# A change to a kernel

A Trainium2 kernel in raw Bass. Each change is traced through the code before it is run; then its result is given, and at the end why.

## The inputs

From the reference program:

~~~python
D_MODEL = 1024
BATCH = 1
SEQ = 256
DEPTH = 2
HEAD_DIM = 64
ROPE_THETA = 10000.0
A_HEADS = 8
A_CONFIGS = ((128, 1), (512, 4), (2048, 16))
B_HEADS = 8
B_KV_HEADS = 2
B_WINDOW = 128
C_HEADS = 8
IDX_HEADS = 8
IDX_DIM = 64
TOPK_MAX = 256
QUERY_BLOCK = 128
BAND_BLOCK = 128
D_FF = 2816
LN_EPS = 1e-5
DN_ALPHA = (2 * DEPTH) ** 0.25
DN_BETA = (8 * DEPTH) ** -0.25
A_W = A_HEADS * HEAD_DIM
B_QW = B_HEADS * HEAD_DIM
B_KW = B_KV_HEADS * HEAD_DIM
C_W = C_HEADS * HEAD_DIM
IN_SIZES = (A_W, A_W, A_W,
            B_QW, B_KW, B_KW,
            C_W, HEAD_DIM, HEAD_DIM,
            IDX_HEADS * IDX_DIM, IDX_DIM, IDX_HEADS,
            D_MODEL, D_MODEL, D_MODEL)
D_IN = sum(IN_SIZES)
D_ATTN = D_MODEL // 2
ATTN_HEADS = D_ATTN // HEAD_DIM
Q_BLOCK = 128
D_CONV = D_MODEL // 4
CONV_K = 3
D_POOL = D_MODEL // 4
POOL_WINDOWS = (2, 4, 8, 16)
POOL_GROUPS = len(POOL_WINDOWS)
POOL_GROUP_DIM = D_POOL // POOL_GROUPS
POOL_OUT_DIM = D_MODEL // POOL_GROUPS
def setup_inputs(seed=0):
    out = dict(first_inputs(seed))
    for name, value in second_inputs(seed + 1).items():
        if name != "x":
            out[name + "_2"] = value
    return out
def setup_inputs(seed=0):
    import zlib
    import numpy as np
    out = dict(_drawn_inputs(seed))
    spreads = {}
    factors = {'sink_b': 8.0, 'q_norm_g_2': 8.0, 'k_norm_g_2': 8.0, 'norm_ffn_g_2': 2.988}
    for name, (base, spread) in spreads.items():
        noise = np.random.default_rng([zlib.crc32(name.encode()), seed]).standard_normal(out[name].shape)
        drawn = base * np.exp(spread * noise) if base else spread * noise
        out[name] = __import__('jax').numpy.asarray(drawn.astype(out[name].dtype))
    for name, factor in factors.items():
        out[name] = (out[name] * factor).astype(out[name].dtype)
    return out
~~~

## The kernel

This version passes the check below. Parts that the changes do not touch are left out, as marked.

~~~python
from contextlib import ExitStack
import numpy as np
import concourse.bass as bass
from concourse import mybir
F32 = mybir.dt.float32
F32R = mybir.dt.float32r
I32 = mybir.dt.int32
ALU = mybir.AluOpType
ACT = mybir.ActivationFunctionType
AX = mybir.AxisListType.X
P = 128
SEQ, DM, LAYERS = 256, 1024, 2
TT = SEQ // P
KT = DM // P
HD = 64
HEADS = 8
DFF = 2816
PANEL = 512
FJ = DFF // 256
RING = 3
CH = 2048
# ... lines 22 to 24 left out
LAG = 16
# ... lines 26 to 32 left out
CHUNKS = {"ffn": 3 * FJ, "mix1": 36, "mix2": 30}
BASE = [sum(CHUNKS[kind] for kind in PHASES[:ph]) for ph in range(len(PHASES) + 1)]
G = [base // RING for base in BASE]
FFNS = [ph for ph, kind in enumerate(PHASES) if kind == "ffn"]
# ... lines 37 to 41 left out
def two_pi_parts():
    rest, parts = 2 * np.pi, []
    for _ in range(4):
        step = 2.0 ** (np.floor(np.log2(rest)) - 7)
        part = np.floor(rest / step) * step
# ... lines 47 to 49 left out
def shape_constants():
# ... lines 51 to 59 left out
    inv = 10000.0 ** (-np.arange(0, HD, 2) / HD)
    wide = np.concatenate(
        [np.eye(P), np.broadcast_to(np.concatenate([inv, inv]), (P, HD)), mask_a, mask_b, causal, up_to], 1)
    pool = np.zeros((P, 2, SEQ))
    for ch in range(2):
        for half in range(2):
            w = (2, 4, 8, 16)[2 * ch + half]
            pool[64 * half:64 * half + 64, ch] = 1.0 / np.minimum(np.arange(SEQ) + 1.0, w)
    return {"c_wide": wide.astype(np.float32), "c_pool": pool.astype(np.float32)}
def build_program(nc, d, out):
    with ExitStack() as ctx:
        def sem(name):
            return ctx.enter_context(nc.semaphore(name))
        def sb(name, shape, dt=F32, scope=ctx):
# ... lines 74 to 88 stand in the diff
        mask_a, mask_b, causal, up_to = (wide[:, P + HD + i * SEQ:P + HD + (i + 1) * SEQ] for i in range(4))
        cos = sb("cos", [P, TT, HD])
        sin = sb("sin", [P, TT, HD])
        stats = sb("stats", [P, TT, 2, 6])
        mean_var = sb("mean_var", [P, TT, 2])
        var_eps = sb("var_eps", [P, TT, 16])
        rstd = sb("rstd", [P, TT, 16])
        sum_sq = sb("sum_sq", [P, TT, 2])
        qk_var = sb("qk_var", [P, 2, TT, HEADS])
        qk_rstd = sb("qk_rstd", [P, 2, TT, HEADS])
        minus_half = sb("minus_half", [P, 16])
        with ExitStack() as ff:
# ... lines 101 to 110 stand in the diff
            turns = sb("turns", [P, TT, HD], scope=ff)
            hn = sb("hn", [P, TT, DM], scope=ff)
            mix_gain = sb("mix_gain", [P, DM], scope=ff)
        with ExitStack() as mx:
            q_raw = sb("q_raw", [P, TT, PANEL], scope=mx)
            rope_out = sb("rope_out", [P, TT, PANEL], scope=mx)
            S_sb = sb("S_sb", [P, 6, PANEL], scope=mx)
            merged = S_sb[:, 0:4, :].rearrange("p (t n) c -> p t (n c)", t=TT)
            misc = sb("misc", [P, TT, MISC_W], scope=mx)
            gates = sb("gates", [P, TT, 3 * DM], scope=mx)
            qi_T = sb("qi_T", [P, 4, SEQ], scope=mx)
            qc_T = sb("qc_T", [P, 4, SEQ], scope=mx)
            kx_T = sb("kx_T", [P, 4, SEQ], scope=mx)
            va = sb("va", [P, TT, 512], scope=mx)
            pT = sb("pT", [P, CH], scope=mx)
            bias_c = sb("bias_c", [P, TT, SEQ], scope=mx)
            max8 = sb("max8", [P, TT, 8], scope=mx)
            nmax = sb("nmax", [P, TT, 3, HEADS], scope=mx)
            rsum = sb("rsum", [P, TT, 3, HEADS], scope=mx)
            rinv = sb("rinv", [P, TT, HEADS], scope=mx)
            sink = sb("sink", [P, HEADS], scope=mx)
# ... lines 132 to 160 stand in the diff
        u_pad = misc[:].rearrange("p t c -> p (t c)")[:, 0:2 * (LAG + SEQ)].rearrange("p (c s) -> p c s", c=2)
        kx_flat = kx_T[:].rearrange("p a b -> p (a b)")
        run_a = kx_flat[:, 0:2 * (LAG + SEQ)].rearrange("p (c s) -> p c s", c=2)
        neg_cT = kx_flat[:, 2 * (LAG + SEQ):2 * (LAG + SEQ) + SEQ]
        window_d = bias_c
        logf_wide = pT[:, 0:2 * P].rearrange("p (t c) -> p t c", t=TT)
        relu = pT[:, 0:1024].rearrange("p (b c) -> p b c", b=2)
        qa_T = qi_T
        addend = [tmp[:], pT[:, 0:PANEL]]
        o_tile = [S_sb[:, 0, :], S_sb[:, 1, :]]
# ... lines 171 to 178 left out
        raw_loaded = [sem(f"raw_loaded{i}") for i in range(RING)]
        misc_loaded = [sem(f"misc_loaded{i}") for i in range(2)]
        hi_done = sem("hi_done")
        lo_done = sem("lo_done")
        chunk_used = sem("chunk_used")
        x_ready = sem("x_ready")
        xT_psum = sem("xT_psum")
        xT_hi_done = sem("xT_hi_done")
        xT_lo_done = sem("xT_lo_done")
# ... lines 188 to 193 stand in the diff
        hT_lo_done = sem("hT_lo_done")
        acc_ready = sem("acc_ready")
        ln_step = [sem(f"ln_step{tok}") for tok in range(TT)]
        var_ready = sem("var_ready")
        rstd_ready = sem("rstd_ready")
        gb_loaded = sem("gb_loaded")
        stored = sem("stored")
        sink_loaded = sem("sink_loaded")
        rope_step = sem("rope_step")
# ... lines 203 to 231 left out
        class Mixer:
            def __init__(self, tag, jobs, order, total, last_chunk, ready_no, first_gate, first_branch):
                self.ticket = {job: k for k, job in enumerate(jobs)}
# ... lines 235 to 257 left out
        def chunk_no(g, i):
            return g * RING + (i + 1)
        def slot(ph, i):
            return EXTRA if i == 0 else (BASE[ph] + i - ph - 1) % RING
        def wait_slot(act, ph, g, i):
            if i == 0:
                if ph:
                    act.wait_ge(chunk_used, chunk_no(G[ph - 1], 0) + RING)
            elif i < 4:
                act.wait_ge(chunk_used, chunk_no(g, i) - 1)
            else:
                act.wait_ge(chunk_used, chunk_no(g, i))
        def sp_chunk(sp, g, i, pieces):
            sp.wait_ge(lo_done, chunk_no(g, i))
# ... lines 272 to 277 left out
        def act_split(act, ph, g, i, n=CH):
            act.wait_ge(raw_loaded[i % RING], loaded(g, i))
            wait_slot(act, ph, g, i)
            act.activation(cut(w_hi, slot(ph, i), n), cut(w_raw, i % RING, n), ACT.Copy).then_inc(hi_done, 1)
# ... lines 282 to 286 left out
        def dve_split(dve, ph, g, i, n=CH):
            dve.wait_ge(hi_done, chunk_no(g, i))
            dve.tensor_tensor(cut(w_lo, slot(ph, i), n), cut(w_raw, i % RING, n), cut(w_hi, slot(ph, i), n).bitcast(F32),
                              ALU.subtract).then_inc(lo_done, 1)
        def three(pe, dst, hi, lo, whi, wlo, start, stop):
            pe.matmul(dst, hi, whi, start=start, stop=False, skip_group_check=True)
            pe.matmul(dst, hi, wlo, start=False, stop=False, skip_group_check=True)
            return pe.matmul(dst, lo, whi, start=False, stop=stop, skip_group_check=True)
        def pe_part(pe, at, dst, tok, k0, nk, first, last, hiT, loT, n=PANEL, col=0, pitch=PANEL):
# ... lines 296 to 302 left out
        def pe_transposes(pe, ph, buf, ready, base, tok):
            for half in range(2):
# ... lines 305 to 307 left out
                for q in range(4):
                    kt = 4 * half + q
                    mm = pe.transpose(T[half][:, q * P:(q + 1) * P], buf[:, tok, kt * P:(kt + 1) * P], ident)
                mm.then_inc(xT_psum, 1)
        def pe_first_panel(pe, ph, g, banks, ready, src, n=PANEL):
            for tok in range(TT):
                pe_transposes(pe, ph, *src, tok)
                for h in range(2):
                    pe.wait_ge(lo_done, chunk_no(g, h) + RING)
                    pe.wait_ge(xT_lo_done, ph * 4 + (2 * tok + h + 1))
                    mm = pe_part(pe, slot(ph, h), banks[tok], tok, 4 * h, 4, h == 0, h == 1, xT_hi, xT_lo, n)
                    if tok == 1:
                        mm.then_inc(chunk_used, 1)
                    elif h == 1:
                        mm.then_inc(ready, 1)
        def act_xT(act, ph, tok):
            for half in range(2):
                act.wait_ge(xT_psum, ph * 4 + (2 * tok + half + 1))
                act.activation(xT_hi[:, 4 * half:4 * half + 4, tok * P:(tok + 1) * P],
                               T[half].rearrange("p (k c) -> p k c", k=4), ACT.Copy).then_inc(xT_hi_done, 1)
        def dve_xT(dve, ph, tok, halves=(0, 1)):
            for half in halves:
                dve.wait_ge(xT_hi_done, ph * 4 + (2 * tok + half + 1))
                o = (slice(None), slice(4 * half, 4 * half + 4), slice(tok * P, (tok + 1) * P))
                dve.tensor_tensor(xT_lo[o], T[half].rearrange("p (k c) -> p k c", k=4),
                                  xT_hi[o].bitcast(F32), ALU.subtract).then_inc(xT_lo_done, 1)
        def sp_ffn(sp, ph, w_in, w_out, after_first=None):
            g = G[ph]
            def load_in(gg, i, k, h):
                v = w_raw[:, i % RING, :].rearrange("p (t s c) -> p t s c", t=4, s=2)
                sp_chunk(sp, gg, i, [(v[:, :, s, :], w_in[h, :, :, s, bass.ds(k * 256, 256)]) for s in range(2)])
            def load_out(gg, i, k):
                v = w_raw[:, i % RING, :].rearrange("p (t c) -> p t c", t=2)
                sp_chunk(sp, gg, i, [(v[:, t, :], w_out[bass.ds(k * 256 + t * P, P), :]) for t in range(2)])
            load_in(g, 0, 0, 0)
            if after_first is not None:
# ... lines 344 to 346 left out
            load_in(g, 3, 1, 1)
            load_out(g, 4, 0)
            if ph < PH2:
                sp_gain_bias(sp, ph, d["ln_g"][ph // 3, ph % 3, :], d["ln_b"][ph // 3, ph % 3, :])
            if ph < LAST and PHASES[ph + 1] == "mix2":
                sp.wait_ge(x_ready, ph * 4 + 4)
                sp.dma_start(mix_gain[:], d["norm_mix_g_2"][(ph + 1 - PH2) // 2].partition_broadcast(P)).then_inc(gain_loaded, 16)
            with sp.Fori(1, FJ - 1) as j:
                load_in(g + j, 2, j + 1, 0)
# ... lines 356 to 382 stand in the diff
            pe_first_panel(pe, ph, g, O[0:2], gu_ready, src)
            def h_transposes():
# ... lines 385 to 417 stand in the diff
                for tok in range(TT):
                    if tok == 0:
                        act.wait_ge(gu_ready, f * FJ + 1)
                    else:
# ... lines 422 to 499 stand in the diff
        def banks_of(ph):
            return FFN_BANKS if PHASES[ph] == "ffn" else MIX_BANKS
        def wait_bank(dve, ph, tok, n):
            ends = BASE[ph + 1] + RING
            if tok == 0:
                dve.wait_ge(acc_ready, ACC_BEFORE[ph] + n + 1)
            elif n == 1:
                dve.wait_ge(chunk_used, ends)
            elif PHASES[ph] == "ffn":
                dve.wait_ge(acc_ready, ACC_BEFORE[ph] + 3)
            else:
                dve.wait_ge(chunk_used, ends - 1)
        def ln_sum(dve, ph, tok, n):
            wait_bank(dve, ph, tok, n)
            xs = x[:, tok, n * PANEL:(n + 1) * PANEL]
            dve.scalar_tensor_tensor(xs, xs, DN_ALPHA, banks_of(ph)[tok][n][:, :], ALU.mult,
                                     ALU.add).then_inc(ln_step[tok], 1)
            dve.wait_ge(ln_step[tok], ph * LN_STEPS + 2 * n + 1)
            dve.bn_stats(stats[:, tok, n, :], xs).then_inc(ln_step[tok], 1)
        def ln_variance(dve, ph, tok):
# ... lines 520 to 522 left out
            dve.tensor_scalar(var_eps[:, tok, 0:1], mean_var[:, tok, 1:2], LN_EPS, None, ALU.add).then_inc(var_ready, 1)
        def ln_apply(dve, ph, tok, rstd_no):
            dve.wait_ge(gb_loaded, ph * 32 + 32)
            dve.wait_ge(rstd_ready, rstd_no)
            for n in range(2):
                c = slice(n * PANEL, (n + 1) * PANEL)
                dve.scalar_tensor_tensor(x[:, tok, c], x[:, tok, c], mean_var[:, tok, 0:1], gb[:, 0, c],
                                         ALU.subtract, ALU.mult).then_inc(ln_step[tok], 1)
                dve.wait_ge(ln_step[tok], ph * LN_STEPS + 6 + n)
                dve.scalar_tensor_tensor(x[:, tok, c], x[:, tok, c], rstd[:, tok, 0:1], gb[:, 1, c],
                                         ALU.mult, ALU.add).then_inc(x_ready, 1)
        def pool_rstd(pool, no, tok):
            pool.wait_ge(var_ready, no)
# ... lines 536 to 540 left out
        SMALL = [O[2], O[3], T[0], T[1]]
# ... lines 542 to 579 left out
        for at in ((11, 0), (11, 1), (12, 0), (13, 0), (13, 1), (14, 0), (15, 0), (16, 0)):
# ... lines 581 to 583 left out
        def sp_mix1(sp, ph, l):
# ... lines 585 to 587 left out
            for h in range(2):
                sp.wait_ge(lo_done, chunk_no(g, h))
# ... lines 590 to 612 left out
        def pe_common(pe, M, ph, l, ml):
# ... lines 614 to 623 left out
            def panel(i, n=PANEL):
                for h in range(2):
                    pe.wait_ge(lo_done, chunk_no(g, 2 * i + h) + RING)
# ... lines 627 to 632 left out
                    mm.then_inc(chunk_used, 1)
# ... lines 634 to 664 left out
            def branch(i, n, half):
                ch = M.last_chunk(i)
                pe.wait_ge(lo_done, chunk_no(g, ch) + RING)
# ... lines 668 to 674 left out
                mm.then_inc(chunk_used, 1)
# ... lines 676 to 683 left out
            def out_product(n, chunk):
                par = (M.total + n) % 2
                pe.wait_ge(lo_done, chunk_no(g, chunk) + RING)
# ... lines 687 to 689 left out
                mm.then_inc(chunk_used, 1)
            def out_product_end(chunk):
                for tok in range(TT):
                    for n in range(2):
                        if tok == 0:
                            pe.wait_ge(lo_done, chunk_no(g, chunk + n) + RING)
                        mm = pe_part(pe, slot(ph, chunk + n), m_banks(M.total + n)[tok], tok, 4, 4, False, True, xT_hi, xT_lo)
                        mm.then_inc(chunk_used if tok == 1 else acc_ready, 1)
# ... lines 698 to 769 left out
        def act_common(act, M, ph, l):
# ... lines 771 to 775 left out
            def panel_wait(i, tok):
                if (i, tok) in M.ready_no:
                    act.wait_ge(M.panel_ready, l * M.panels + M.ready_no[i, tok])
                else:
                    act.wait_ge(chunk_used, chunk_no(g, M.last_chunk(i)) + RING)
# ... lines 781 to 798 left out
            def p_transposed(n):
                for u, (tile, heads) in enumerate(UNITS):
                    b, src = ready(("pT", n, u))
                    c = u % 4 * PANEL
                    act.activation(pT[:, c:c + PANEL], src[:, :], ACT.Copy).then_inc(M.w_free[b], 1)
            def o_split(n):
                for tok in range(TT):
                    b, src = ready(("oT", n, tok))
                    act.activation(oT_hi[n][:, :, tok * P:(tok + 1) * P], src.rearrange("p (k c) -> p k c", k=4),
                                   ACT.Copy).then_inc(M.split_hi, 1)
            def gate(i):
                for tok in range(TT):
                    panel_wait(i, tok)
                    c = (i - M.first_gate) * PANEL
                    act.activation(gates[:, tok, c:c + PANEL], m_banks(i)[tok][:, :], ACT.Tanh,
                                   scale=0.5).then_inc(M.m_free[i % 2][tok], 1)
            def merged_hi(half):
                for tok in range(TT):
                    b, src = ready(("mT", half, tok))
                    act.activation(xT_hi[:, 4 * half:4 * half + 4, tok * P:(tok + 1) * P],
                                   src.rearrange("p (k c) -> p k c", k=4), ACT.Copy, scale=0.5).then_inc(M.split_hi, 1)
            return ready, panel_wait, splits, exps, p_transposed, o_split, gate, merged_hi
        def act_mix1(act, ph, l):
            g = G[ph]
            M = M1
            ready, panel_wait, splits, exps, p_transposed, o_split, gate, merged_hi = act_common(act, M, ph, l)
            def to_q_raw(r):
                for tok in range(TT):
# ... lines 827 to 829 left out
                    act.activation(q_raw[:, tok, :], m_banks(r)[tok][:, :], ACT.Copy).then_inc(M.m_free[r % 2][tok], 1)
            for tok in range(TT):
                panel_wait(0, tok)
                act.activation(misc[:, tok, :], A[tok][:, 0:MISC_W], ACT.Copy).then_inc(M.m_free[0][tok], 1)
# ... lines 834 to 848 left out
            exps("B")
            splits(7)
            for tok in range(TT):
                panel_wait(6, tok)
                act.activation(va[:, tok, :], A[tok][:, :], ACT.Copy).then_inc(M.m_free[0][tok], 1)
# ... lines 854 to 857 left out
            exps("C")
# ... lines 859 to 864 left out
            exps("A")
# ... lines 866 to 880 left out
        def pool_sums(pool, M, l, ml, panels):
            s = 0
            for i, half in panels:
                for tok in range(TT):
# ... lines 885 to 888 left out
                    pool.tensor_tensor(m, m, addend[tok], ALU.add).then_inc(merge_step, 1)
                    s += 1
        def pool_mix1(pool, l):
            M = M1
            n = 0
            for r in range(ROPES):
                for tok in range(TT):
# ... lines 896 to 911 left out
                    pool.tensor_tensor(outs[-1], src, c, ALU.mult).then_inc(rope_step, 1)
                    if r or tok:
                        pool.wait_ge(rope_done, l * (ROPES * TT) + (r * TT + tok))
                    pool.tensor_tensor(t[:, :, 0:32], src[:, :, 32:64], s0, ALU.mult).then_inc(rope_step, 1)
                    pool.tensor_tensor(t[:, :, 32:64], src[:, :, 0:32], s1, ALU.mult).then_inc(rope_step, 1)
                    n += 3
                    pool.wait_ge(rope_step, l * ROPE_STEPS + n)
                    for o in outs[:-1]:
                        pool.tensor_tensor(o, outs[-1], t, ALU.add).then_inc(rope_step, 1)
# ... lines 921 to 923 left out
                    pool.tensor_tensor(outs[-1], outs[-1], t, ALU.add).then_inc(rope_done, 1)
# ... lines 925 to 929 left out
        def dve_common(dve, M, ph, l, ml):
# ... lines 931 to 938 left out
            def panel_wait(i, tok):
                if (i, tok) in M.ready_no:
                    dve.wait_ge(M.panel_ready, l * M.panels + M.ready_no[i, tok])
                else:
                    dve.wait_ge(chunk_used, chunk_no(g, M.last_chunk(i)) + RING)
            def normalise(n):
                i = M.order.index(n)
                for tile in range(TT):
                    dve.wait_ge(M.exp_done, l * M.attn + (i * 6 + (2 if tile == 0 else 6)))
                    r = rsum[:, tile, i, :]
                    if n == "B":
                        dve.wait_ge(sink_exp, l * 2 + (tile + 1))
                        dve.tensor_tensor(r, r, sinkm[:, tile, :], ALU.add).then_inc(M.rinv_step, 1)
                        dve.wait_ge(M.rinv_step, l * M.recips + (2 * tile + 1))
                    dve.reciprocal(rinv[:, tile, :], r).then_inc(M.rinv_step, 1)
                    k = 2 * tile + 2 if n == "B" else 2 * ("B" in M.order) + 2 * i + tile + 1
                    dve.wait_ge(M.rinv_step, l * M.recips + k)
                    b, src = ready(("pv", n, tile))
                    dve.tensor_tensor(o_tile[tile].rearrange("p (h e) -> p h e", e=HD),
                                      src.rearrange("p (h e) -> p h e", e=HD),
                                      rinv[:, tile, :].unsqueeze(2).broadcast_to([P, HEADS, HD]),
                                      ALU.mult).then_inc(M.w_free[b], 1)
            def o_split(n):
                for tok in range(TT):
# ... lines 963 to 965 left out
                    dve.tensor_tensor(oT_lo[n][o], src.rearrange("p (k c) -> p k c", k=4),
                                      oT_hi[n][o].bitcast(F32), ALU.subtract).then_inc(M.w_free[b], 1)
            def merge(i, gate, half, sums):
                for tok in range(TT):
# ... lines 970 to 974 left out
                    dve.scalar_tensor_tensor(m if sums is None else addend[tok], gates[:, tok, c:c + PANEL], 1.0,
                                             m_banks(i)[tok][:, :], ALU.add, ALU.mult).then_inc(M.m_free[i % 2][tok], 1)
            def merged_lo(half):
                for tok in range(TT):
# ... lines 979 to 981 left out
                    dve.scalar_tensor_tensor(xT_lo[o], src.rearrange("p (k c) -> p k c", k=4), 0.5,
                                             xT_hi[o].bitcast(F32), ALU.mult, ALU.subtract).then_inc(M.w_free[b], 1)
            return ready, splits, panel_wait, normalise, o_split, merge, merged_lo
        def dve_mix1(dve, ph, l):
# ... lines 986 to 994 left out
            step = [0]
# ... lines 996 to 998 left out
            def stepped_wait():
                dve.wait_ge(acc_step, l * ACC_STEPS + step[0])
# ... lines 1001 to 1032 left out
            def logits(n):
# ... lines 1034 to 1036 left out
                for u, (tile, heads) in enumerate(UNITS):
# ... lines 1038 to 1040 left out
                         "C": bias_c[:, tile, 0:keys]}[n]
                    s = S_sb[:, u, :].rearrange("p (h k) -> p h k", k=keys)
                    dve.scalar_tensor_tensor(s, src.rearrange("p (h k) -> p h k", k=keys), SCALE,
                                             m.unsqueeze(1).broadcast_to([P, len(heads), keys]),
                                             ALU.mult, ALU.add).then_inc(M.w_free[b], 1)
# ... lines 1046 to 1048 left out
                    if n == "B":
# ... lines 1050 to 1055 left out
                        if u in (1, 5):
                            dve.wait_ge(M.smax, l * M.attn + (u + 1))
                            dve.tensor_tensor(sinkm[:, tile, :], nmax[:, tile, i, :], sink[:],
                                              ALU.add).then_inc(smax_step, 1)
# ... lines 1060 to 1105 left out
        def dve_head(dve, ph, tok, gain, rstd_no):
            dve.wait_ge(row_sq[tok], (ph - PH2) * 2 + 2)
            dve.scalar_tensor_tensor(var_eps[:, tok, 0:1], sum_sq[:, tok, 0:1], RMS_EPS, sum_sq[:, tok, 1:2], ALU.add,
                                     ALU.add).then_inc(var_ready, 1)
# ... lines 1110 to 1112 left out
            for n in range(2):
                c = slice(n * PANEL, (n + 1) * PANEL)
                dve.scalar_tensor_tensor(hn[:, tok, c], x[:, tok, c], rstd[:, tok, 0:1], gain[:, c],
                                         ALU.mult, ALU.mult).then_inc(hn_ready, 1)
        def dve_tail(dve, ph, tok, n):
            wait_bank(dve, ph, tok, n)
            xs = x[:, tok, n * PANEL:(n + 1) * PANEL]
            dve.tensor_tensor(xs, xs, banks_of(ph)[tok][n][:, :], ALU.add).then_inc(x_ready, 1)
        def sp_mix2(sp, ph, l):
# ... lines 1122 to 1131 left out
            sp.dma_start(wf_raw[:], forget_columns).then_inc(small_loaded, 16)
            sp.dma_start(forget[:, 0, 0, :], d["forget_b_2"][l].partition_broadcast(P)).then_inc(small_loaded, 16)
            sp.dma_start(qk_gain[:, 0, :], d["k_norm_g_2"][l].partition_broadcast(P)).then_inc(small_loaded, 16)
            sp.dma_start(qk_gain[:, 1, :], d["q_norm_g_2"][l].partition_broadcast(P)).then_inc(small_loaded, 16)
            with nc.allow_non_contiguous_dma(reason="a channel's taps, one channel per partition"):
                for c in range(2):
                    taps = d["conv_w_2"][l].rearrange("j (c p) -> c p j", p=P)[c]
                    sp.dma_start(conv_taps[:, c, :], taps).then_inc(small_loaded, 16)
            sp.dma_start(inv_count[:], d["c_pool"]).then_inc(small_loaded, 16)
# ... lines 1141 to 1159 left out
        def pe_mix2(pe, ph, l):
# ... lines 1161 to 1183 left out
            def running_sums():
# ... lines 1185 to 1192 left out
                pe.matmul(dst[:, P:SEQ], logf_wide[:, 1, :], up_to[:, 0:P], start=False, stop=True,
                          skip_group_check=True).then_inc(M.w_ready[b], 1)
            def channel_panel(i):
                for h in range(2):
                    pe.wait_ge(lo_done, chunk_no(g, 2 * i + h) + RING)
# ... lines 1198 to 1208 left out
                    mm.then_inc(chunk_used, 1)
            def pool_product():
                pe.wait_ge(lo_done, chunk_no(g, POOL_CHUNK) + RING)
                pe.wait_ge(pool_lo_done, l + 1)
                for i in (11, 12):
                    half = slice(64 * (i - 11), 64 * (i - 11) + 64)
                    for tok in range(TT):
# ... lines 1216 to 1222 left out
                        mm.then_inc(*((M.panel_ready, 1) if i == 11 or tok == 0 else (chunk_used, 1)))
            def conv_product():
                pe.wait_ge(lo_done, chunk_no(g, CONV_CHUNK) + RING)
                pe.wait_ge(conv_lo_done, l + 1)
                for i in (13, 14):
                    for tok in range(TT):
# ... lines 1229 to 1231 left out
                        mm.then_inc(*((M.panel_ready, 1) if i == 13 or tok == 0 else (chunk_used, 1)))
# ... lines 1233 to 1275 left out
        def act_mix2(act, ph, l):
            g = G[ph]
            M = M2
            ready, panel_wait, splits, exps, p_transposed, o_split, gate, merged_hi = act_common(act, M, ph, l)
# ... lines 1280 to 1287 left out
            act.activation(wf[:, :, 0:HEADS], wf_raw[:], ACT.Copy).then_inc(wf_hi_done, 1)
# ... lines 1289 to 1735 left out
~~~

## The check

Each version is built for the chip and then run in the instruction-level simulator with its race detector on. The run must end, and the outputs must be finite and agree with the reference within bounds. A version can fail by a data race, a semaphore race, a deadlock, NaN or inf, wrong values, a read of memory that it has not written, or a refusal by the build. The simulator fills memory that was never written with NaN and refuses most reads of bytes that still belong to an earlier tile.

## Change 1, to the kernel above

~~~diff
--- before.py
+++ after.py
@@ -74,15 +74,44 @@
             return scope.enter_context(nc.sbuf_tensor(name, shape, dt))
         def bank(name):
             return ctx.enter_context(nc.psum_tensor(name, [P, PANEL], F32))
-        A = [bank("bankA0"), bank("bankA1")]
+        gate_banks = ctx.enter_context(nc.psum_tensor("bankG", [P, 2, PANEL], F32))
+        up_banks = ctx.enter_context(nc.psum_tensor("bankU", [P, 2, PANEL], F32))
         O = [bank(f"bankO{i}") for i in range(4)]
-        T = [bank("bankT0"), bank("bankT1")]
-        w_raw = sb("w_raw", [P, RING, CH])
+        A = [gate_banks[:, 0, :], up_banks[:, 0, :]]
+        T = [gate_banks[:, 1, :], up_banks[:, 1, :]]
         w_hi = sb("w_hi", [P, RING + 1, CH], F32R)
         w_lo = sb("w_lo", [P, RING + 1, CH], F32R)
+        xT = sb("xT", [P, KT, 2, SEQ], F32R)
+        xT_hi, xT_lo = xT[:, :, 0, :], xT[:, :, 1, :]
+        with ExitStack() as down:
+            hT_hi = sb("hT_hi", [P, 2, SEQ], F32R, scope=down)
+            hT_lo = sb("hT_lo", [P, 2, SEQ], F32R, scope=down)
+            last_hi = sb("last_hi", [P, 2, SEQ], F32R, scope=down)
+            last_lo = sb("last_lo", [P, 2, SEQ], F32R, scope=down)
+        oT_hi = {"B": sb("oT_hiB", [P, 4, SEQ], F32R)}
+        oT_lo = {"B": sb("oT_loB", [P, 4, SEQ], F32R)}
+        with ExitStack() as channels:
+            conv_hi = sb("conv_hi", [P, 2, SEQ], F32R, scope=channels)
+            conv_lo = sb("conv_lo", [P, 2, SEQ], F32R, scope=channels)
+            pool_hi = sb("pool_hi", [P, 2, SEQ], F32R, scope=channels)
+            pool_lo = sb("pool_lo", [P, 2, SEQ], F32R, scope=channels)
+            z_pad = sb("z_pad", [P, 2, 2 + SEQ], scope=channels)
+            run_b = sb("run_b", [P, 2, LAG + SEQ], scope=channels)
+            inv_count = sb("inv_count", [P, 2, SEQ], scope=channels)
+            conv_taps = sb("conv_taps", [P, 2, 3], scope=channels)
+            wf_raw = sb("wf_raw", [P, KT, HEADS], scope=channels)
+            wf = sb("wf", [P, KT, 2 * HEADS], F32R, scope=channels)
+            qk_gain = sb("qk_gain", [P, 2, HD], scope=channels)
+            forget = sb("forget", [P, 4, TT, HEADS], scope=channels)
+        oT_hi["C"] = sb("oT_hiC", [P, 4, SEQ], F32R)
+        oT_lo["C"] = sb("oT_loC", [P, 4, SEQ], F32R)
+        with ExitStack() as early:
+            ka_T = sb("ka_T", [P, 4, SEQ], scope=early)
+            rope_tmp = sb("rope_tmp", [P, PANEL], scope=early)
+        oT_hi["A"] = sb("oT_hiA", [P, 4, SEQ], F32R)
+        oT_lo["A"] = sb("oT_loA", [P, 4, SEQ], F32R)
+        w_raw = sb("w_raw", [P, RING, CH])
         x = sb("x", [P, TT, DM])
-        xT_hi = sb("xT_hi", [P, KT, SEQ], F32R)
-        xT_lo = sb("xT_lo", [P, KT, SEQ], F32R)
         wide = sb("wide", [P, 128 + 4 * SEQ + HD])
         ident = wide[:, 0:P]
         inv_freq = wide[:, P:P + HD]
@@ -101,10 +130,8 @@
             gb = sb("gb", [P, 2, DM], scope=ff)
             h_sb = sb("h_sb", [P, 512], scope=ff)
             th_sb = sb("th_sb", [P, 512], scope=ff)
-            hT_hi = sb("hT_hi", [P, 2, SEQ], F32R, scope=ff)
-            hT_lo = sb("hT_lo", [P, 2, SEQ], F32R, scope=ff)
-            last_hi = sb("last_hi", [P, 2, SEQ], F32R, scope=ff)
-            last_lo = sb("last_lo", [P, 2, SEQ], F32R, scope=ff)
+            g_sb = sb("g_sb", [P, 2, SEQ], scope=ff)
+            u_sb = sb("u_sb", [P, 2, SEQ], scope=ff)
             pos_i = sb("pos_i", [P, TT], I32, scope=ff)
             pos_f = sb("pos_f", [P, TT], scope=ff)
             ang = sb("ang", [P, TT, HD], scope=ff)
@@ -132,29 +159,6 @@
             sinkm = sb("sinkm", [P, TT, HEADS], scope=mx)
             tmp = sb("tmp", [P, PANEL], scope=mx)
             qb_T = sb("qb_T", [P, 4, SEQ], scope=mx)
-            oT_hi = {"B": sb("oT_hiB", [P, 4, SEQ], F32R, scope=mx)}
-            oT_lo = {"B": sb("oT_loB", [P, 4, SEQ], F32R, scope=mx)}
-            with ExitStack() as m1:
-                oT_hi["C"] = sb("oT_hiC", [P, 4, SEQ], F32R, scope=m1)
-                oT_lo["C"] = sb("oT_loC", [P, 4, SEQ], F32R, scope=m1)
-                with ExitStack() as early:
-                    ka_T = sb("ka_T", [P, 4, SEQ], scope=early)
-                    rope_tmp = sb("rope_tmp", [P, PANEL], scope=early)
-                oT_hi["A"] = sb("oT_hiA", [P, 4, SEQ], F32R, scope=m1)
-                oT_lo["A"] = sb("oT_loA", [P, 4, SEQ], F32R, scope=m1)
-            with ExitStack() as m2:
-                conv_hi = sb("conv_hi", [P, 2, SEQ], F32R, scope=m2)
-                conv_lo = sb("conv_lo", [P, 2, SEQ], F32R, scope=m2)
-                pool_hi = sb("pool_hi", [P, 2, SEQ], F32R, scope=m2)
-                pool_lo = sb("pool_lo", [P, 2, SEQ], F32R, scope=m2)
-                z_pad = sb("z_pad", [P, 2, 2 + SEQ], scope=m2)
-                run_b = sb("run_b", [P, 2, LAG + SEQ], scope=m2)
-                inv_count = sb("inv_count", [P, 2, SEQ], scope=m2)
-                conv_taps = sb("conv_taps", [P, 2, 3], scope=m2)
-                wf_raw = sb("wf_raw", [P, KT, HEADS], scope=m2)
-                wf = sb("wf", [P, KT, 2 * HEADS], F32R, scope=m2)
-                qk_gain = sb("qk_gain", [P, 2, HD], scope=m2)
-                forget = sb("forget", [P, 4, TT, HEADS], scope=m2)
         q2_T, k2_T = qi_T, qc_T
         oT_hi["D"], oT_lo["D"] = oT_hi["B"], oT_lo["B"]
         cx_sb, cb_sb = qb_T[:, 0:2, :], qb_T[:, 2:4, :]
@@ -188,6 +192,10 @@
         gu_ready = sem("gu_ready")
         th_ready = sem("th_ready")
         t1_done = sem("t1_done")
+        gl_copied = sem("gl_copied")
+        gate_summed = sem("gate_summed")
+        ul_copied = sem("ul_copied")
+        up_summed = sem("up_summed")
         h_ready = sem("h_ready")
         hT_psum = sem("hT_psum")
         hT_hi_done = sem("hT_hi_done")
@@ -356,27 +364,35 @@
                 load_in(g + j, 3, j + 1, 1)
                 load_out(g + j, 4, j)
             load_out(g, 32, FJ - 1)
-        H_STEPS = FJ + 1
+        GATE_STEPS, UP_STEPS = FJ - 1, FJ
+        TH_STEPS, H_STEPS, HT_STEPS = FJ + 1, FJ + 2, FJ + 1
         def pe_ffn(pe, ph, src):
             g, f = G[ph], FFNS.index(ph)
-            def down(i, tok, first, last, hi, lo, done=None):
-                for n in range(2):
+            def down(i, tok, columns, first, last, hi, lo, done=None):
+                for n in columns:
                     mm = pe_part(pe, slot(ph, i), O[2 * tok + n], tok, 0, 2, first, last, hi, lo, col=n * PANEL, pitch=DM)
                     if done is not None:
                         mm.then_inc(done[n], 1)
                 return mm
-            def gate_up(gg, i, between=None):
+            def gate_up(gg, i, k, between=None):
                 for h in range(2):
                     if h == 1 and between:
                         between()
                     pe.wait_ge(lo_done, chunk_no(gg, i + h) + RING)
-                    for s in range(2):
+                    for s, banks in enumerate((gate_banks, up_banks)):
+                        if h == 0:
+                            if s == 0:
+                                pe.wait_ge(gate_summed, f * GATE_STEPS + (k - 1))
+                            else:
+                                pe.wait_ge(up_summed, f * UP_STEPS + (k - 1))
                         for q in range(2):
                             for t in range(4):
                                 c = t * PANEL + s * 256 + q * P
-                                mm = three(pe, A[s][:, q * SEQ:(q + 1) * SEQ], w_hi[:, slot(ph, i + h), c:c + P],
-                                           w_lo[:, slot(ph, i + h), c:c + P], xT_hi[:, 4 * h + t, :],
-                                           xT_lo[:, 4 * h + t, :], h == 0 and q == 0 and t == 0, h == 1 and t == 3)
+                                at, kt = slot(ph, i + h), 4 * h + t
+                                pe.matmul(banks[:, q, :], w_hi[:, at, c:c + P], xT[:, kt, :, :].rearrange("p u c -> p (u c)"),
+                                          start=h == 0 and t == 0, stop=h == 1 and t == 3, skip_group_check=True)
+                                mm = pe.matmul(banks[:, q, 0:SEQ], w_lo[:, at, c:c + P], xT_hi[:, kt, :], start=False,
+                                               stop=h == 1 and t == 3, skip_group_check=True)
                         if h == 1 and s == 0:
                             mm.then_inc(gu_ready, 1)
                     mm.then_inc(chunk_used, 1)
@@ -385,33 +401,34 @@
                 for tok in range(TT):
                     pe.wait_ge(h_ready, f * H_STEPS + (tok + 1))
                     for t in range(2):
-                        mm = pe.transpose(T[0][:, (2 * t + tok) * P:(2 * t + tok + 1) * P],
+                        mm = pe.transpose(O[2][:, (2 * t + tok) * P:(2 * t + tok + 1) * P],
                                           h_sb[:, tok * 256 + t * P:tok * 256 + (t + 1) * P], ident)
                 mm.then_inc(hT_psum, 1)
-            gate_up(g, 2, between=h_transposes)
-            pe.wait_ge(hT_lo_done, f * FJ + 1)
+            both = range(2)
+            gate_up(g, 2, 1, between=h_transposes)
+            pe.wait_ge(hT_lo_done, f * HT_STEPS + 1)
             pe.wait_ge(lo_done, chunk_no(g, 4) + RING)
             for tok in range(TT):
-                mm = down(4, tok, True, False, hT_hi, hT_lo)
+                mm = down(4, tok, both, True, False, hT_hi, hT_lo)
             mm.then_inc(chunk_used, 1)
             with pe.Fori(1, FJ - 2) as j:
-                pe.wait_ge(h_ready, f * H_STEPS + (j + 2))
-                gate_up(g + j, 2)
-                pe.wait_ge(hT_lo_done, f * FJ + (j + 1))
+                gate_up(g + j, 2, j + 1)
+                pe.wait_ge(hT_lo_done, f * HT_STEPS + (j + 1))
                 pe.wait_ge(lo_done, chunk_no(g + j, 4) + RING)
                 for tok in range(TT):
-                    mm = down(4, tok, False, False, hT_hi, hT_lo)
+                    mm = down(4, tok, both, False, False, hT_hi, hT_lo)
                 mm.then_inc(chunk_used, 1)
-            pe.wait_ge(h_ready, f * H_STEPS + FJ)
-            gate_up(g, 29)
-            pe.wait_ge(hT_lo_done, f * FJ + (FJ - 1))
+            gate_up(g, 29, FJ - 1)
+            pe.wait_ge(hT_lo_done, f * HT_STEPS + (FJ - 1))
             pe.wait_ge(lo_done, chunk_no(g, 31) + RING)
-            down(31, 0, False, False, hT_hi, hT_lo)
-            pe.wait_ge(hT_lo_done, f * FJ + FJ)
+            down(31, 0, both, False, False, hT_hi, hT_lo)
+            down(31, 1, (0,), False, False, hT_hi, hT_lo)
+            pe.wait_ge(hT_lo_done, f * HT_STEPS + FJ)
             pe.wait_ge(lo_done, chunk_no(g, 32) + RING)
-            down(32, 0, False, True, last_hi, last_lo, (acc_ready, acc_ready))
-            down(31, 1, False, False, hT_hi, hT_lo).then_inc(chunk_used, 1)
-            down(32, 1, False, True, last_hi, last_lo, (acc_ready, chunk_used))
+            down(32, 0, both, False, True, last_hi, last_lo, (acc_ready, acc_ready))
+            down(31, 1, (1,), False, False, hT_hi, hT_lo).then_inc(chunk_used, 1)
+            pe.wait_ge(hT_lo_done, f * HT_STEPS + (FJ + 1))
+            down(32, 1, both, False, True, last_hi, last_lo, (acc_ready, chunk_used))
         def act_ffn(act, ph, prefetch, before_last=None):
             g, f = G[ph], FFNS.index(ph)
             def first_tanh():
@@ -422,78 +439,118 @@
                         act.wait_ge(chunk_used, chunk_no(g, 1) + RING)
                     act.activation(th_sb[:, tok * 256:(tok + 1) * 256], O[tok][:, 0:256], ACT.Tanh,
                                    scale=0.5).then_inc(th_ready, 1)
+            def gate_low(k):
+                act.wait_ge(gu_ready, f * FJ + (k + 1))
+                act.wait_ge(t1_done, f * TH_STEPS + (k + 1))
+                act.activation(g_sb[:], gate_banks[:, :, SEQ:], ACT.Copy).then_inc(gl_copied, 1)
             def tanh(k):
+                act.wait_ge(gate_summed, f * GATE_STEPS + k)
                 act.wait_ge(h_ready, f * H_STEPS + (k + 1))
-                act.wait_ge(gu_ready, f * FJ + (k + 1))
-                act.activation(th_sb[:], A[0][:, :], ACT.Tanh, scale=0.5).then_inc(th_ready, 1)
-            def hT(k, dst, gg=None):
+                act.activation(th_sb[:].rearrange("p (t c) -> p t c", t=2), g_sb[:], ACT.Tanh,
+                               scale=0.5).then_inc(th_ready, 1)
+            def up_low(k, used, cols=slice(0, SEQ)):
+                act.wait_ge(chunk_used, used)
+                act.wait_ge(h_ready, f * H_STEPS + (k + 1))
+                act.activation(u_sb[:, :, cols], up_banks[:, :, SEQ:][:, :, cols], ACT.Copy).then_inc(ul_copied, 1)
+            def hT(k, gg):
                 act.wait_ge(h_ready, f * H_STEPS + (k + 2))
-                if gg is not None:
-                    act.wait_ge(chunk_used, chunk_no(gg, 1) + RING)
-                act.activation(dst[:], h_sb[:].rearrange("p (t c) -> p t c", t=2), ACT.Copy).then_inc(hT_hi_done, 1)
+                act.wait_ge(chunk_used, chunk_no(gg, 1) + RING)
+                act.activation(hT_hi[:], h_sb[:].rearrange("p (t c) -> p t c", t=2), ACT.Copy).then_inc(hT_hi_done, 1)
             first_tanh()
             act_split(act, ph, g, 4)
             act.wait_ge(hT_psum, f + 1)
-            act.activation(hT_hi[:], T[0].rearrange("p (k c) -> p k c", k=2), ACT.Copy).then_inc(hT_hi_done, 1)
+            act.activation(hT_hi[:], O[2].rearrange("p (k c) -> p k c", k=2), ACT.Copy).then_inc(hT_hi_done, 1)
             act_split(act, ph, g, 5)
+            gate_low(1)
             tanh(1)
+            up_low(1, chunk_no(g, 3) + RING)
             act_split(act, ph, g, 6)
-            hT(1, hT_hi, g + 1)
+            hT(1, g + 1)
             with act.Fori(1, FJ - 2) as j:
                 act_split(act, ph, g + j, 4)
                 act_split(act, ph, g + j, 5)
+                gate_low(j + 1)
                 tanh(j + 1)
+                up_low(j + 1, chunk_no(g + j, 3) + RING)
                 act_split(act, ph, g + j, 6)
-                hT(j + 1, hT_hi, g + (j + 1))
+                hT(j + 1, g + (j + 1))
             act_split(act, ph, g, 31)
             act_split(act, ph, g, 32)
             prefetch(0)
             if before_last is not None:
                 before_last()
+            gate_low(FJ - 1)
             tanh(FJ - 1)
-            hT(FJ - 1, last_hi)
+            for tok in range(TT):
+                up_low(FJ - 1, chunk_no(g, 30) + RING, slice(tok * P, (tok + 1) * P))
+            for tok in range(TT):
+                act.wait_ge(h_ready, f * H_STEPS + (FJ + 1 + tok))
+                c = slice(tok * P, (tok + 1) * P)
+                act.activation(last_hi[:, :, c], h_sb[:].rearrange("p (t c) -> p t c", t=2)[:, :, c],
+                               ACT.Copy).then_inc(hT_hi_done, 1)
             prefetch(1)
         def dve_ffn(dve, ph, h_scale, prefetch, before_last=None):
             g, f = G[ph], FFNS.index(ph)
-            def swiglu(n, th, gate, up, h, wait_up=None):
+            def first_swiglu(tok):
+                n = f * TH_STEPS + (tok + 1)
+                c = slice(tok * 256, (tok + 1) * 256)
+                th = th_sb[:, c]
                 dve.wait_ge(th_ready, n)
-                dve.scalar_tensor_tensor(th, th, 1.0, gate, ALU.add, ALU.mult).then_inc(t1_done, 1)
+                dve.scalar_tensor_tensor(th, th, 1.0, O[tok][:, 0:256], ALU.add, ALU.mult).then_inc(t1_done, 1)
                 dve.wait_ge(t1_done, n)
-                if wait_up is not None:
-                    dve.wait_ge(chunk_used, wait_up)
-                dve.scalar_tensor_tensor(h, th, h_scale, up, ALU.mult, ALU.mult).then_inc(h_ready, 1)
-            def step(k, gg, i):
-                swiglu(f * H_STEPS + (k + 2), th_sb[:], A[0][:, :], A[1][:, :], h_sb[:], chunk_no(gg, i) + RING)
-            def hT(k, hi, lo):
-                dve.wait_ge(hT_hi_done, f * FJ + (k + 1))
-                dve.tensor_tensor(lo[:], h_sb[:].rearrange("p (t c) -> p t c", t=2), hi[:].bitcast(F32),
+                dve.scalar_tensor_tensor(h_sb[:, c], th, h_scale, O[tok][:, 256:512], ALU.mult, ALU.mult).then_inc(h_ready, 1)
+            def gate(k):
+                dve.wait_ge(gl_copied, f * GATE_STEPS + k)
+                dve.tensor_tensor(g_sb[:], gate_banks[:, :, 0:SEQ], g_sb[:], ALU.add).then_inc(gate_summed, 1)
+                dve.wait_ge(th_ready, f * TH_STEPS + (k + 2))
+                th = th_sb[:].rearrange("p (t c) -> p t c", t=2)
+                dve.scalar_tensor_tensor(th, th, 1.0, g_sb[:], ALU.add, ALU.mult).then_inc(t1_done, 1)
+            def up(k, no, cols=slice(0, SEQ)):
+                dve.wait_ge(ul_copied, f * UP_STEPS + no)
+                u = u_sb[:, :, cols]
+                dve.tensor_tensor(u, up_banks[:, :, 0:SEQ][:, :, cols], u, ALU.add).then_inc(up_summed, 1)
+                dve.wait_ge(up_summed, f * UP_STEPS + no)
+                dve.wait_ge(t1_done, f * TH_STEPS + (k + 2))
+                dve.scalar_tensor_tensor(h_sb[:].rearrange("p (t c) -> p t c", t=2)[:, :, cols],
+                                         th_sb[:].rearrange("p (t c) -> p t c", t=2)[:, :, cols], h_scale, u,
+                                         ALU.mult, ALU.mult).then_inc(h_ready, 1)
+            def hT(k):
+                dve.wait_ge(hT_hi_done, f * HT_STEPS + (k + 1))
+                dve.tensor_tensor(hT_lo[:], h_sb[:].rearrange("p (t c) -> p t c", t=2), hT_hi[:].bitcast(F32),
                                   ALU.subtract).then_inc(hT_lo_done, 1)
             dve_split(dve, ph, g, 2)
             dve_split(dve, ph, g, 3)
             for tok in range(TT):
-                c = slice(tok * 256, (tok + 1) * 256)
-                swiglu(f * H_STEPS + (tok + 1), th_sb[:, c], O[tok][:, 0:256], O[tok][:, 256:512], h_sb[:, c])
+                first_swiglu(tok)
             dve_split(dve, ph, g, 4)
-            dve.wait_ge(hT_hi_done, f * FJ + 1)
-            dve.tensor_tensor(hT_lo[:], T[0].rearrange("p (k c) -> p k c", k=2), hT_hi[:].bitcast(F32),
+            dve.wait_ge(hT_hi_done, f * HT_STEPS + 1)
+            dve.tensor_tensor(hT_lo[:], O[2].rearrange("p (k c) -> p k c", k=2), hT_hi[:].bitcast(F32),
                               ALU.subtract).then_inc(hT_lo_done, 1)
             dve_split(dve, ph, g, 5)
-            step(1, g, 3)
+            gate(1)
+            up(1, 1)
             dve_split(dve, ph, g, 6)
-            hT(1, hT_hi, hT_lo)
+            hT(1)
             with dve.Fori(1, FJ - 2) as j:
                 dve_split(dve, ph, g + j, 4)
                 dve_split(dve, ph, g + j, 5)
-                step(j + 1, g + j, 3)
+                gate(j + 1)
+                up(j + 1, j + 1)
                 dve_split(dve, ph, g + j, 6)
-                hT(j + 1, hT_hi, hT_lo)
+                hT(j + 1)
             dve_split(dve, ph, g, 31)
             dve_split(dve, ph, g, 32)
             prefetch(0)
             if before_last is not None:
                 before_last()
-            step(FJ - 1, g, 30)
-            hT(FJ - 1, last_hi, last_lo)
+            gate(FJ - 1)
+            for tok in range(TT):
+                up(FJ - 1, FJ - 1 + tok, slice(tok * P, (tok + 1) * P))
+            for tok in range(TT):
+                c = slice(tok * P, (tok + 1) * P)
+                dve.wait_ge(hT_hi_done, f * HT_STEPS + (FJ + tok))
+                dve.tensor_tensor(last_lo[:, :, c], h_sb[:].rearrange("p (t c) -> p t c", t=2)[:, :, c],
+                                  last_hi[:, :, c].bitcast(F32), ALU.subtract).then_inc(hT_lo_done, 1)
             prefetch(1)
         FFN_BANKS, MIX_BANKS = [O[0:2], O[2:4]], [[O[0], A[0]], [O[1], A[1]]]
         LN_STEPS = 7
~~~

### Trace

1. The hunks in order.
 - Banks: `bankG` and `bankU` [P,2,512] replace A0, A1, T0, T1; A and T become slices of them.
 - SBUF: `xT` joins hi and lo; `down`, oT, `channels` and `early` move out of ff and mx; `w_raw` moves later.
 - ff loses the hT and last buffers and gains `g_sb`, `u_sb`; mx loses oT, m1 and m2.
 - Semaphores `gl_copied`, `gate_summed`, `ul_copied`, `up_summed` are added.
 - `pe_ffn`: new step constants, 512-column moving operand, new bank waits, first transposes into O[2], the last product reordered.
 - `act_ffn`: `gate_low`, `up_low`, and the last step split by token.
 - `dve_ffn`: sums of halves, and the last step split by token.

2. PSUM shape. Each new tensor takes 4 KiB per partition, two banks; with O[0..3] the total is 8 banks. A matmul into `banks[:, q, :]` writes 512 fp32, one bank. Its moving operand `xT[:, kt, :, :]` flattened is 256 hi columns then 256 lo columns, contiguous. Columns 0:256 collect w_hi·x_hi plus w_lo·x_hi; columns 256:512 collect w_hi·x_lo. Their sum has the same three products as `three`. `start` at h=0, t=0 falls once per q, hence once per bank, so no group clears another's bits. The arithmetic closes.

3. SBUF placement. `down` is 4 × 2 KiB, under oT_hiB and oT_loB (8192 bytes). `channels` is 8192+2064+2176+2048+24+256+512+512+256 = 16040 bytes, under oT C (8192) and oT A (8192), 16384. So `w_raw` starts beyond `channels`. oT left mx with the same bytes, so growth is nil there.

4. Does `down` over oT B race between phases? ACT writes `hT_hi` after `hT_psum`, raised by PE behind its mixer matmuls, which complete in program order. In the reverse direction the mixer's oT writes await PE results issued behind the ffn products. `g_sb` and `u_sb` sit over S_sb's third and fourth panels; their first writes wait on `gu_ready` and `chunk_used`, again behind PE's transposes of `merged`. The shift of `hn` reaches mixer writers whose deciding lines are partly left out.

5. First transposes into O[2]. Before `PH2`, the bank's last reader in the previous ffn is the token-1 layer norm, before `x_ready`, which gates the first panel. ACT then copies it, DVE subtracts after `hT_hi_done`, and `down(4, 1, ...)` overwrites it only after `hT_lo_done >= f*HT_STEPS + 1`. Ordered.

6. Counts, FJ = 11, f = 0. `t1_done`: 2 first, then k=1..10, total 12 = TH_STEPS. `h_ready`: 2, then 9 for k=1..9, then 2, total 13 = H_STEPS. `hT_hi_done`: 1+9+2 = 12 = HT_STEPS. `gl_copied` and `gate_summed`: 10 = GATE_STEPS. `ul_copied` and `up_summed`: 9+2 = 11 = UP_STEPS. All agree.

7. First trip, k=1. PE waits `gate_summed >= 0` and `up_summed >= 0`; T's earlier readers were awaited through `xT_lo_done` up to 4. `gate_low(1)` waits gu_ready 2 and t1_done 2. DVE waits gl_copied 1, adds, and raises gate_summed to 1; `tanh(1)` waits 1 and h_ready 2. `up_low(1)` waits chunk_used for chunk 3; DVE waits ul_copied 1 before reading `up_banks`. ACT's read is finished before DVE's begins.

8. Middle trip, k=5. PE may start gate writes at gate_summed 4 and up writes at up_summed 4; each bank's ACT copy precedes that sum. `hT_hi` is rewritten after `chunk_no(gg, 1) + RING`, the count at which the previous down product has finished. Does removing `h_ready` from PE expose a bank? The two summed semaphores cover both readers of both tensors. No cycle: each wait points to an earlier step.

9. The last product: `down(31, 1, (0,))` runs early, `down(32, 0)` waits hT_lo_done 11, `down(32, 1)` waits 12. acc_ready gets three increments, and chunk_used one each for chunks 31 and 32, in order. `wait_bank` still matches.

10. The last up step, k=10. ACT runs
 `for tok in range(TT): up_low(FJ - 1, chunk_no(g, 30) + RING, slice(...))`.
 Both trips wait on the same chunk_used value and on h_ready 11, already met. The first copy, columns 256:384 of both up banks, raises ul_copied to 10; the second, columns 384:512 of both banks, follows at once. DVE's `up(FJ - 1, FJ - 1 + tok, ...)` for tok 0 waits ul_copied >= 10 and then reads `up_banks[:, :, 0:SEQ][:, :, 0:128]`.

11. Does anything hold DVE's token-0 add until ACT's second copy has ended? That copy raises 11, which only token 1 awaits. DVE's earlier waits in `gate(10)` are for gl_copied and th_ready 12, both raised before either up copy. ACT's second copy does not wait for up_summed. Hence ACT reads columns 384:512 and DVE reads columns 0:128 of the same two banks, all partitions, unordered in either direction. The bytes are disjoint, so an address comparison alone shows nothing; the bank is the question.

12. The Trainium skill's PSUM page states that ScalarE and VectorE on one bank and quadrant at the same time collide, reads against reads and disjoint columns included, and that colliding readers mostly get wrong data. The schedule favours overlap: DVE is released when ACT's first copy completes, just as ACT enters the second. Steps 7 and 8 lack this, because a single copy covers all columns before DVE starts.

13. Other operands: each DVE instruction takes at most one PSUM input; every write to PSUM is by PE. `h_sb` halves in the last step are disjoint between ACT's read and DVE's write, and each half's reader waits on its own h_ready value. `g_sb` and `u_sb` are written by ACT before DVE reads them.

14. Weighing. Bank shapes, counts and reuse close; the one unordered pair is the last token-split copy against the add in `up_banks`, met in the first ffn phase. The remaining doubt is whether two reads with disjoint columns are reported as a bank conflict. The forecast is a PSUM bank conflict at ul_copied 10.

Verdict before the run: it fails with a data race (chance of passing: 37 in 100).

### Result

The version failed with a data race.

~~~text
PsumBankConflict: PSUM bank conflict (core 0): DVE READ(bankU) and the earlier Activation READ(bankU) both use PSUM bank 2, partitions 0-31, and nothing orders them: the earlier instruction is Activation instruction #84 and engine DVE is only synchronized with Activation instructions through #83.
Prior Instruction I-8870 : ACT Activation wait:S[h_ready]>=11 out=[dt.float32@u_sb_set+128:[[512, 128], [256, 2], [1, 128]]] in=[dt.float32@bankU_set+384:[[1024, 128], [512, 2], [1, 128]], 0, 1, 0] func=ActivationFunctionType.Copy  update:S[ul_copied]++1
Current Instruction I-10737 : DVE TensorTensor wait:S[ul_copied]>=10 out=[dt.float32@u_sb_set:[[512, 128], [256, 2], [1, 128]]] in=[dt.float32@bankU_set:[[1024, 128], [512, 2], [1, 128]], dt.float32@u_sb_set:[[512, 128], [256, 2], [1, 128]]] op=AluOpType.add  update:S[up_summed]++1
~~~

## Trying a fix

Steps 10 and 11 found this: Activation #84, the copy of `bankU` from column 384, raises `ul_copied` to 11, while DVE's token-0 add waits only for 10 and knows ACT through #83. DVE needs both split copies finished before its first read of either up bank.

~~~diff
--- before.py
+++ after.py
@@ -545,4 +545,5 @@
                 before_last()
             gate(FJ - 1)
+            dve.wait_ge(ul_copied, f * UP_STEPS + FJ)
             for tok in range(TT):
                 up(FJ - 1, FJ - 1 + tok, slice(tok * P, (tok + 1) * P))
~~~

Nine whole copies and two split ones make 11, which is FJ and UP_STEPS, so the new wait covers both ACT reads before either DVE add. ACT's second copy needs only `chunk_used` and `h_ready` 11, both already supplied, so no cycle forms. No increment changes. The remaining risk is a hazard in the later mixer phases, where moved tiles meet left-out lines; the first run stopped before showing them. Chance of passing: 77 in 100.

The patched version passed the check.

The run confirms the wait: with it the whole check passes, mixer phases included; the patched version was not run on a chip. The patch cures the fault, since ACT's two split reads of `bankU` in the last step now end before DVE's first read of it in that step. It gives up the overlap of token 0's add with the second copy, so splitting `up_low` no longer releases that add earlier. The sums, products and `last_hi` copies stay split by token.

## Why change 1 failed

The deciding rule, from the Trainium skill's PSUM page, is that ScalarE and VectorE collide when they access one bank and quadrant at the same time, reads against reads and disjoint columns included. Before the change ACT's tanh read `A[0]` once and DVE waited for `th_ready`; in these trips DVE alone read `A[1]`. A chip would be harmed when the reads overlap: an error status, and readers that mostly get wrong data. That is not run here.

The trace in hindsight. The forecast was right, at the pair and the phase it named. Step 11 decided it, with the words "which only token 1 awaits"; step 12 supplied the bank rule.

The result settles the doubt left in step 14: two reads of disjoint columns are reported as a bank conflict. The end of step 4, on the shift of `hn`, rested on left-out lines. The patched version, which keeps that layout, passes the simulator, and no second fault showed.

To carry over. When one engine's PSUM read is split into parts with an increment each, check that another engine's access to the same bank and quadrant is ordered, before or after, against every part that touches them, even where their columns are disjoint.
